# A change to a kernel

A Trainium2 kernel in Tile. Each change is traced through the code before it is run; then its result is given, and at the end why.

## The reference

~~~python
import numpy as np
def setup_inputs():
    batch, seq, dim, out_dim = 16, 1024, 512, 768
    return {
        "x": np.random.randn(batch, seq, dim).astype(np.float32),
        "gamma": np.ones(dim, dtype=np.float32),
        "weight": np.random.randn(dim, out_dim).astype(np.float32) * 0.1,
        "eps": np.float32(1e-5),
    }
def reference(x: np.ndarray, gamma: np.ndarray, weight: np.ndarray,
              eps: float) -> np.ndarray:
    rms = np.sqrt(np.mean(x ** 2, axis=-1, keepdims=True) + eps)
    x_norm = x / rms * gamma
    return np.matmul(x_norm, weight).astype(np.float32)
import numpy as _np_drawn
_drawn = setup_inputs
def setup_inputs():
    _np_drawn.random.seed(186132697)
    return _drawn()
~~~

## The kernel

This version passes the check below.

~~~python
from contextlib import ExitStack
import concourse.bass as bass
import concourse.tile as tile
from concourse import bass_utils, mybir
from concourse._compat import with_exitstack
from concourse.masks import make_identity
from concourse import _compat as _cc
_cc.warn_once_per_call_stack = lambda *a, **k: None
if hasattr(_cc, "log"):
    _cc.log.warn_once_per_call_stack = lambda *a, **k: None
F32 = mybir.dt.float32
BF16 = mybir.dt.bfloat16
AF = mybir.ActivationFunctionType
@with_exitstack
def kernel_body(
    ctx: ExitStack,
    tc: tile.TileContext,
    x: bass.AP,
    gamma: bass.AP,
    weight: bass.AP,
    eps: float,
    out: bass.AP,
):
    nc = tc.nc
    P = 128
    x = x.flatten_outer_dims()
    out = out.flatten_outer_dims()
    N, D = x.shape
    _, O = out.shape
    K = D // P
    NT = N // P
    NP = NT // 2
    XG, OG = 16, 8
    AHEAD = 20
    WIDE = 512
    def stretches(group, parts):
        first, size, i = {}, {}, 0
        for g in range(NT // group):
            for n in parts.get(g, [group]):
                for t in range(i, i + n):
                    first[t], size[t] = i, n
                i += n
        return first, size
    last = NT // OG - 1
    x_first, x_size = stretches(XG, {0: [2, 2, 4, 8], **{g: [8, 8] for g in (1, 4, 5, 6, 7)}})
    o_first, o_size = stretches(OG, {0: [2, 2, 4], 1: [4, 4], last: [4, 4]})
    def rows(ap, i, n):
        base, t = (x_first[i], x_size[i]) if i < XG else (i - i % XG, XG)
        return ap[base * P:(base + t) * P, :].rearrange("(p t) d -> p t d", t=t)[:, i - base:i - base + n, :]
    singles = ctx.enter_context(tc.tile_pool(name="singles", bufs=1))
    xin = ctx.enter_context(tc.tile_pool(name="xin", bufs=2))
    xbp = ctx.enter_context(tc.tile_pool(name="xb", bufs=4))
    junk = ctx.enter_context(tc.tile_pool(name="junk", bufs=2))
    stats = ctx.enter_context(tc.tile_pool(name="stats", bufs=4))
    xt_pool = ctx.enter_context(tc.tile_pool(name="xt", bufs=4))
    quad_in = ctx.enter_context(tc.tile_pool(name="quad_in", bufs=2))
    quad_out = ctx.enter_context(tc.tile_pool(name="quad_out", bufs=2))
    tpsum = ctx.enter_context(tc.tile_pool(name="tpsum", bufs=2, space=bass.MemoryType.PSUM))
    opsum = ctx.enter_context(tc.tile_pool(name="opsum", bufs=3, space=bass.MemoryType.PSUM))
    outp = ctx.enter_context(tc.tile_pool(name="out", bufs=3))
    x_tiles, xb_tiles, tp_tiles, rstd_of, xT_tiles, o_tiles, norm_sums = {}, {}, {}, {}, {}, {}, {}
    def held(tiles, group, i, n=1):
        return tiles[i // group][:, i % group:i % group + n, :]
    def load(i):
        if i // XG not in x_tiles:
            x_tiles[i // XG] = xin.tile([P, XG, D], F32, name="xt")
        nc.sync.dma_start(out=held(x_tiles, XG, i, x_size[i]), in_=rows(x, i, x_size[i]))
    starts = [i for i in range(NT) if x_first[i] == i]
    def load_until(i):
        while starts and starts[0] < i:
            load(starts.pop(0))
    def cast(i, engine, n=1):
        if i // 2 not in xb_tiles:
            xb_tiles[i // 2] = xbp.tile([P, 2, D], BF16, name="xb")
        engine.tensor_copy(out=xb_tiles[i // 2][:, i % 2:i % 2 + n, :], in_=held(x_tiles, XG, i, n))
    def square(i, ssq):
        jk = junk.tile([P, D], BF16, name="jk")
        nc.scalar.activation(out=jk, in_=held(x_tiles, XG, i)[:, 0, :], func=AF.Square, accum_out=ssq)
    def root(i, n, ssq):
        rms = stats.tile([P, 4], F32, name="rms")
        nc.scalar.activation(out=rms[:, :n], in_=ssq[:, :n], func=AF.Sqrt, scale=1.0 / D, bias=eps_sb)
        rstd = stats.tile([P, 4], F32, name="rstd")
        nc.vector.reciprocal(out=rstd[:, :n], in_=rms[:, :n])
        for t in range(n):
            rstd_of[i + t] = rstd[:, t:t + 1]
    def norms(i, n):
        ssq = stats.tile([P, 4], F32, name="ssq")
        for t in range(n):
            square(i + t, ssq[:, t:t + 1])
        root(i, n, ssq)
    def norms_by_four(j):
        if j % 2:
            norm_sums[j] = stats.tile([P, 4], F32, name="ssq")
        ssq = norm_sums[j - (j + 1) % 2]
        for t in range(2):
            square(2 * j + t, ssq[:, 2 * (1 - j % 2) + t:2 * (1 - j % 2) + t + 1])
        if j % 2 == 0:
            root(2 * j - 2, 4, ssq)
        elif j == NP - 1:
            root(2 * j, 2, ssq)
    def transpose_word(j, t, h):
        if j not in tp_tiles:
            tp_tiles[j] = tpsum.tile([P, 2, 2, P], F32, name="tp")
        words = xb_tiles[j].rearrange("p a d -> p (a d)").bitcast(F32)
        lo = t * (D // 2) + h * P
        nc.tensor.transpose(out=tp_tiles[j][:, t, h, :], in_=words[:, lo:lo + P], identity=ident_f)
    def evac(j, t=0, n=2):
        if j not in xT_tiles:
            xT_tiles[j] = xt_pool.tile([P, 2, 2, P, 2], BF16, name="xT")
        src = tp_tiles.pop(j).rearrange("p t h m -> p t (h m)").bitcast(BF16)
        dst = xT_tiles[j].rearrange("p t h m c -> p t (h m c)")
        nc.vector.tensor_copy(out=dst[:, t:t + n, :], in_=src[:, t:t + n, :])
    def transpose_tile(i):
        for h in range(2):
            transpose_word(i // 2, i % 2, h)
        evac(i // 2, i % 2, 1)
    B = 32
    quads, quad_moves = {}, []
    def quad_of(j):
        return j // 2 if (2 * j) % XG >= XG - 4 and 2 * j >= XG else None
    def cast_quad(q):
        quads[q] = quad_in.tile([P, 4, D], BF16, name="xq")
        nc.gpsimd.tensor_copy(out=quads[q], in_=held(x_tiles, XG, 4 * q, 4))
        turned = quad_out.tile([P, 4, 2, P, 2], BF16, name="xTq")
        for n in range(2):
            xT_tiles[2 * q + n] = turned[:, 2 * n:2 * n + 2]
        words = quads.pop(q).rearrange("p t d -> p (t d)").bitcast(F32).rearrange("p (a w) -> p a w", w=P)
        out_words = turned.rearrange("p t h m c -> p (t h m c)").bitcast(F32).rearrange("p (a m) -> p a m", m=P)
        for tokens in range(0, P, B):
            for features in range(0, P, B):
                quad_moves.append((out_words[features:features + B, :, tokens:tokens + B],
                                   words[tokens:tokens + B, :, features:features + B]))
    def move_quad(n):
        for _ in range(min(n, len(quad_moves))):
            dst, src = quad_moves.pop(0)
            nc.vector.transpose(out=dst, in_=src)
    def scale(engine, dst, src, r):
        if engine is nc.scalar:
            nc.scalar.mul(out=dst, in_=src, mul=r)
        else:
            nc.vector.tensor_single_scalar(out=dst, in_=src, scalar=r, op=mybir.AluOpType.mult)
    def accumulator():
        return opsum.tile([P, 2, WIDE], F32, name="ops").rearrange("p a b -> p (a b)")
    def out_tile(i):
        if i // OG not in o_tiles:
            o_tiles[i // OG] = outp.tile([P, OG, O], F32, name="ot")
        return o_tiles[i // OG][:, i % OG, :]
    def store(i):
        first, n = o_first[i], o_size[i]
        if i == first + n - 1:
            nc.sync.dma_start(out=rows(out, first, n), in_=held(o_tiles, OG, first, n))
    def matmul(i, k, acc, lo, hi):
        nc.tensor.matmul(out=acc[:, lo:hi], lhsT=xT_tiles[i // 2][:, i % 2, k // 2, :, k % 2], rhs=w_bf[:, k, lo:hi],
                         start=(k == 0), stop=(k == K - 1))
    def matmuls(i, acc, ks, feed=None):
        for k in ks:
            matmul(i, k, acc, 0, WIDE)
            if feed:
                feed()
            matmul(i, k, acc, WIDE, O)
    def finish_tile(i, acc, engine):
        scale(engine, out_tile(i), acc[:, :O], rstd_of[i])
        store(i)
    def feeder(pairs, gaps, alone=False):
        queue = [(j, t, h) for j in pairs for t in range(2) for h in range(2)]
        calls = iter(gaps)
        def feed():
            for _ in range(next(calls)):
                j, t, h = queue.pop(0)
                transpose_word(j, t, h)
                if alone and h == 1:
                    evac(j, t, 1)
                elif (t, h) == (1, 1):
                    evac(j)
        return feed
    with tc.manual_schedule():
        g_row = singles.tile([2, P, 2], F32)
        nc.scalar.dma_start(out=g_row, in_=gamma.rearrange("(h w c) -> h w c", w=P, c=2))
        nc.scalar.preload_act_table(AF.Sqrt)
        wv = weight.rearrange("(h w c) o -> w h (c o)", w=P, c=2)
        w_f32 = singles.tile([P, K, O], F32)
        def load_weights(h):
            nc.sync.dma_start(out=w_f32[:, 2 * h:2 * h + 2, :].rearrange("p c o -> p (c o)"), in_=wv[:, h, :])
        load_until(2)
        load_weights(0)
        load_weights(1)
        load_until(2 * XG)
        for _ in range(20):
            nc.sync.drain()
        warm = singles.tile([P, WIDE], BF16)
        nc.vector.memset(warm, 0.0)
        eps_sb = singles.tile([P, 1], F32)
        nc.vector.memset(eps_sb, float(eps))
        ident_f = singles.tile([P, P], F32)
        make_identity(nc, ident_f)
        spare = accumulator()
        def warm_up(n):
            for _ in range(n):
                nc.tensor.matmul(out=spare[:, :WIDE], lhsT=warm[:, :P], rhs=warm, start=True, stop=True)
        w_bf = singles.tile([P, K, O], BF16)
        def weights(k, engine, lo=0, hi=O):
            scale(engine, w_bf[:, k, lo:hi], w_f32[:, k, lo:hi], g_sb[:, k % 2, k // 2:k // 2 + 1])
        warm_up(6)
        gp = tpsum.tile([P, 2, 2], F32, name="tp")
        for c in range(2):
            nc.tensor.transpose(out=gp[:, c, :], in_=g_row[:, :, c], identity=ident_f[:2, :2])
        g_sb = singles.tile([P, 2, 2], F32)
        nc.vector.tensor_copy(out=g_sb, in_=gp)
        cast(0, nc.gpsimd)
        cast(1, nc.gpsimd)
        cast(2, nc.gpsimd, 2)
        norms(0, 2)
        warm_up(4)
        transpose_tile(0)
        transpose_tile(1)
        warm_up(2)
        weights(0, nc.vector, 0, WIDE)
        weights(0, nc.vector, WIDE, O)
        weights(1, nc.scalar)
        acc = [accumulator() for _ in range(2)]
        for i in range(2):
            matmuls(i, acc[i], [0, 1])
        weights(2, nc.vector)
        weights(3, nc.scalar)
        norms(2, 2)
        cast(4, nc.gpsimd)
        cast(5, nc.gpsimd)
        matmuls(0, acc[0], [2, 3])
        finish_tile(0, acc[0], nc.scalar)
        matmuls(1, acc[1], [2, 3], feeder([1], [2, 2], alone=True))
        finish_tile(1, acc[1], nc.vector)
        cast(6, nc.gpsimd, 2)
        mid, one, two, both = ([0, 0, 1, 1, 0, 1, 1, 0], [1, 1, 0, 1, 1, 0, 0, 0], [1, 0, 1, 0, 1, 0, 1, 0],
                               [1, 1, 1, 1, 1, 1, 1, 1])
        for j in range(1, NP):
            load_until((2 * j + AHEAD + XG - 1) // XG * XG)
            if j + 3 < NP and quad_of(j + 3) is None:
                cast(2 * j + 6, nc.gpsimd, 2)
            if (2 * j + 2) % XG == 0 and 2 * j + 2 < NT:
                cast_quad((2 * j + 2 + XG - 4) // 4)
            elif 2 * j >= XG:
                move_quad(3)
            if j < 4:
                norms(2 * j + 2, 2)
            if 3 <= j < NP - 2:
                norms_by_four(j + 2)
            if j < 3:
                feed = feeder([j + 1], mid if j == 1 else one, alone=j == 1)
            elif j == 3:
                feed = feeder([4, 5], both)
            elif j + 2 < NP and quad_of(j + 2) is None:
                feed = feeder([j + 2], two)
            else:
                feed = None
            for i, engine in ((2 * j, nc.scalar), (2 * j + 1, nc.vector)):
                a = accumulator()
                matmuls(i, a, range(K), feed)
                finish_tile(i, a, engine)
_INS = ['x', 'gamma', 'weight', 'eps']
_OUTS = [((16, 1024, 768), 'float32')]
_NUMBERS = {'eps': 9.999999747378752e-06}
def kernel(**inputs):
    import numpy as _np
    import concourse.bacc as _bacc
    import concourse.tile as _tile
    from concourse import mybir as _mybir
    from concourse.bass_utils import run_bass_kernel_spmd as _run
    nc = _bacc.Bacc("TRN2", target_bir_lowering=False, num_devices=1)
    arrays, args = {}, []
    for name in _INS:
        if name in _NUMBERS:
            args.append(_NUMBERS[name])
            continue
        a = _np.ascontiguousarray(inputs[name])
        if a.dtype.kind in "iu":
            a = a.astype(_np.int64)
        arrays[f"in_{name}_dram"] = a
        args.append(nc.dram_tensor(f"in_{name}_dram", a.shape, _mybir.dt.from_np(a.dtype), kind="ExternalInput").ap())
    for i, (shape, dtype) in enumerate(_OUTS):
        dt = _mybir.dt.from_np(_np.dtype(dtype))
        args.append(nc.dram_tensor(f"out_{i}_dram", shape, dt, kind="ExternalOutput").ap())
    with _tile.TileContext(nc) as tc:
        kernel_body(tc, *args)
    r = _run(nc, [arrays], core_ids=[0])
    got = tuple(r.results[0][f"out_{i}_dram"] for i in range(len(_OUTS)))
    return got[0]
~~~

## The check

Each version is built for the chip and then run in the instruction-level simulator with its race detector on. The run must end, and the outputs must be finite and agree with the reference within bounds. A version can fail by a data race, a semaphore race, a deadlock, NaN or inf, wrong values, a read of memory that it has not written, or a refusal by the build. The simulator fills memory that was never written with NaN and refuses most reads of bytes that still belong to an earlier tile. Tile gives a tile its slot at its first write; tiles of one tag take their slots in the order in which the code first writes them, while other ready work may be reordered; a deadlock over slots is found when the kernel is built.

## Change 1, to the kernel above

~~~diff
--- before.py
+++ after.py
@@ -61,10 +61,26 @@
     x_tiles, xb_tiles, tp_tiles, rstd_of, xT_tiles, o_tiles, norm_sums = {}, {}, {}, {}, {}, {}, {}
     def held(tiles, group, i, n=1):
         return tiles[i // group][:, i % group:i % group + n, :]
+    SPLIT, EXTRA = 79, NT
+    STAY, MOVED = [(0, 80), (96, 112)], [((80, 96), (0, 16)), ((112, 128), (64, 80))]
+    def load_split():
+        for lo, hi in STAY:
+            nc.sync.dma_start(out=held(x_tiles, XG, SPLIT)[lo:hi], in_=rows(x, SPLIT, 1)[lo:hi])
+        for (lo, hi), (a, b) in MOVED:
+            nc.sync.dma_start(out=held(x_tiles, XG, EXTRA)[a:b], in_=rows(x, SPLIT, 1)[lo:hi])
+    def store_split():
+        for lo, hi in STAY:
+            nc.sync.dma_start(out=rows(out, SPLIT, 1)[lo:hi], in_=held(o_tiles, OG, SPLIT)[lo:hi])
+    def store_moved():
+        for (lo, hi), (a, b) in MOVED:
+            nc.sync.dma_start(out=rows(out, SPLIT, 1)[lo:hi], in_=held(o_tiles, OG, EXTRA)[a:b])
     def load(i):
         if i // XG not in x_tiles:
             x_tiles[i // XG] = xin.tile([P, XG, D], F32, name="xt")
-        nc.sync.dma_start(out=held(x_tiles, XG, i, x_size[i]), in_=rows(x, i, x_size[i]))
+        n = x_size[i] - (i <= SPLIT < i + x_size[i])
+        nc.sync.dma_start(out=held(x_tiles, XG, i, n), in_=rows(x, i, n))
+        if n < x_size[i]:
+            load_split()
     starts = [i for i in range(NT) if x_first[i] == i]
     def load_until(i):
         while starts and starts[0] < i:
@@ -146,9 +162,15 @@
             o_tiles[i // OG] = outp.tile([P, OG, O], F32, name="ot")
         return o_tiles[i // OG][:, i % OG, :]
     def store(i):
+        if i == EXTRA:
+            store_moved()
+            return
         first, n = o_first[i], o_size[i]
         if i == first + n - 1:
+            n -= i == SPLIT
             nc.sync.dma_start(out=rows(out, first, n), in_=held(o_tiles, OG, first, n))
+            if i == SPLIT:
+                store_split()
     def matmul(i, k, acc, lo, hi):
         nc.tensor.matmul(out=acc[:, lo:hi], lhsT=xT_tiles[i // 2][:, i % 2, k // 2, :, k % 2], rhs=w_bf[:, k, lo:hi],
                          start=(k == 0), stop=(k == K - 1))
@@ -198,6 +220,9 @@
             for _ in range(n):
                 nc.tensor.matmul(out=spare[:, :WIDE], lhsT=warm[:, :P], rhs=warm, start=True, stop=True)
         w_bf = singles.tile([P, K, O], BF16)
+        x_tiles[EXTRA // XG] = singles.tile([P, 1, D], F32, name="xt_moved")
+        nc.gpsimd.memset(x_tiles[EXTRA // XG], 0.0)
+        o_tiles[EXTRA // OG] = singles.tile([P, 1, O], F32, name="ot_moved")
         def weights(k, engine, lo=0, hi=O):
             scale(engine, w_bf[:, k, lo:hi], w_f32[:, k, lo:hi], g_sb[:, k % 2, k // 2:k // 2 + 1])
         warm_up(6)
@@ -256,6 +281,15 @@
                 a = accumulator()
                 matmuls(i, a, range(K), feed)
                 finish_tile(i, a, engine)
+            if 2 * j + 1 == SPLIT - 4:
+                cast(EXTRA, nc.gpsimd)
+                norms(EXTRA, 1)
+            elif 2 * j + 1 == SPLIT - 2:
+                transpose_tile(EXTRA)
+            elif 2 * j + 1 == SPLIT:
+                a = accumulator()
+                matmuls(EXTRA, a, range(K))
+                finish_tile(EXTRA, a, nc.scalar)
 _INS = ['x', 'gamma', 'weight', 'eps']
 _OUTS = [((16, 1024, 768), 'float32')]
 _NUMBERS = {'eps': 9.999999747378752e-06}
~~~

### Trace

**Step 1. The hunks.**
- Hunk 1a: `SPLIT, EXTRA = 79, NT` (128). `STAY` covers partitions 0–79 and 96–111. `MOVED` sends 80–95 to 0–15 and 112–127 to 64–79 of the extra tile. Three DMA helpers are added on `nc.sync`.
- Hunk 1b: `load` drops one tile from the stretch that holds 79 and calls `load_split`. It touches tag `xt` and `xt_moved`.
- Hunk 2: `store` drops tile 79 from its stretch and calls `store_split`; `EXTRA` goes to `store_moved`. It touches `ot`, `ot_moved` and `out`.
- Hunk 3: new singles `xt_moved` [128,1,512] f32, zeroed on GpSimd, under `x_tiles[8]`, and `ot_moved` [128,1,768] f32 under `o_tiles[16]`.
- Hunk 4: cast and norms of tile 128 at j=37, transposes at j=38, matmuls and finish at j=39. It touches tags `xb`, `jk`, `ssq`, `rms`, `rstd`, `tp`, `xT`, `ops`.

**Step 2. The load.** N=16384, NT=128, NP=64. Group 4 (tiles 64–79) has parts `[8, 8]`, so the starts are 64 and 72.
- i=64: `64 <= 79 < 72` is false, n=8.
- i=72: true, n=7. The DMA writes `x_tiles[4][:, 8:15, :]`.
- `load_split` then writes column 15 on partitions 0–79 and 96–111 only.
- Every other start keeps n unchanged.

`load_until((2*j+20+15)//16*16)` gives 64 at j=22 and 80 at j=23. Load 72 is traced at j=23, after hunk 3 has created `x_tiles[8]`. The index `held(x_tiles, 16, 128)` is `x_tiles[8][:, 0:1, :]`, within shape. `rows(x, 79, 1)` has base 64, t=16, column 15, and the `MOVED` slices `[lo:hi]` pair 16 source rows with 16 destination partitions. The keys 8, 16 and pair 64 lie one past the regular ranges 0–7, 0–15 and 0–63, so nothing collides.

**Step 3. Who writes `x_tiles[4][80:96, 15, :]` and `[112:128, 15, :]`?** The writers of `x_tiles[4]` are the load at 64 (columns 0–7), the load at 72 (columns 8–14) and the two `STAY` DMAs. The two `MOVED` DMAs target `held(x_tiles, XG, EXTRA)`. The memset targets `x_tiles[EXTRA // XG]`, which is `xt_moved`. No line writes those 32 partitions × 2048 bytes under the name `x_tiles[4]`.

Tag `xt` has `bufs=2`, so group 4 takes a slot released by an earlier group, group 2 in rotation. That group wrote column 15 on all 128 partitions. The 32 partitions therefore still hold an earlier tile's bytes.

**Step 4. Who reads them?** `cast_quad` runs when `(2*j+2) % 16 == 0`. At j=31 this is 64, and q = (64+16−4)//4 = 19. The line is `nc.gpsimd.tensor_copy(out=quads[q], in_=held(x_tiles, XG, 4 * q, 4))`. With 4q=76 it reads `x_tiles[4][:, 12:16, :]` on all 128 partitions. Column 15 is included and the diff leaves this line unsliced.

A second reader follows. At j=37 `norms_by_four(39)` calls `square(78)` and `square(79)`, and `in_=held(x_tiles, XG, i)[:, 0, :]` again spans 128 partitions. The check states that the simulator refuses most reads of bytes that still belong to an earlier tile. The copy at j=31 is such a read on every schedule, because no ordering can supply a writer that does not exist. This is a fault, provided the build succeeds.

**Step 5. Space.** SBUF bytes per partition:
- xin 2×32768 = 65536; out 3×24576 = 73728.
- xb 8192, junk 2048, xt 8192, quad_in 8192, quad_out 8192.
- stats about 384 with padding.
- singles: w_f32 12288, w_bf 6144, warm 1024, ident 512, small tiles about 100.

The total is near 194,500. The new tiles add 2048+3072 = 5120, giving about 199,700. The Trainium skill, SBUF — State Buffer, puts the usable size at about 208 KiB (212,992). The margin is about 13 KiB.

PSUM: `tp` 2×1 bank plus `ops` 3×2 banks is 8 banks, and no tag is added.

**Step 6. Operand legality.** The partition-sliced accesses starting at 80, 96, 112 and 64 are all DMAs between DRAM and SBUF, same dtype, with partitions in dim 0 and a contiguous last dim. The memset and cast on GpSimd touch SBUF only. Compute on tile 128 starts at partition 0 over 128 partitions. None of these gives the build grounds to refuse.

**Step 7. Slot deadlock at build?**
- `xb` (4 slots): pairs 38 and 39 are quad pairs, so j=35 and j=36 cast nothing. At j=37 `xb[40]` and `xb[64]` are written; j=38 adds 41 and j=39 adds 42. `xb[40]` and `xb[64]` are consumed at j=38, so four slots suffice.
- `xT` (4 slots): j=36 and j=37 have `feed = None`. At j=38 `xT[40]` and `xT[64]` are written, j=39 adds 41 and releases 64, j=40 adds 42 and releases 40. At most three are live.
- `rstd` (4 slots): roots are traced at j=34 (tiles 70–73), j=36 (74–77), j=37 (128), j=38 (78–81), j=40 (82–85). At j=38 the live ones are 74–77, 128 and 78–81: three. At j=40 tile 128 is finished.
- `ssq`: j=37 allocates `norm_sums[39]` and the extra one, which its own `root` releases at once.
- `tp`: `transpose_tile(128)` comes after `evac(40)` popped pair 40, and `evac` pops key 64 straight after.
- `ops`: the extra accumulator's reader is traced directly after its matmuls.

Each slot wait points at readers earlier in program order, so no cycle forms.

**Step 8. The extra tile's own reads.** The memset covers all of `xt_moved` before the `MOVED` DMAs, and Tile orders that write-after-write. Zero rows give ssq=0, rms=sqrt(1e-5), a finite rstd and zero outputs. `cast(128)` writes `xb[64][:, 0:1]`, and `transpose_word` with t=0 reads words 0–255, exactly that half. `evac(64, 0, 1)` reads `tp[:, 0]` and writes `xT[64][:, 0]`, which is what `matmul` reads with `i % 2 = 0`. `norms(128, 1)` uses column 0 alone. All of these are written before being read.

**Step 9. The stores.** Output group 9 is tiles 72–79, n=8, reduced to 7 at i=79. `store_split` covers rows 0–79 and 96–111 of column 15, and `store_moved` covers 80–95 and 112–127 from `ot_moved` partitions 0–15 and 64–79, matching the load map. The DRAM rows are disjoint and complete. The stale token rows reach only their own output rows of tile 79, which are never stored, so the final values would be right if the read were tolerated.

**Step 10. Forecast.** Space, operands and slots give the build no cause to refuse or deadlock. The output mapping is correct. The one fault is the full-partition read of `x_tiles[4]` column 15, first by the GpSimd copy in `cast_quad(19)` at j=31 and again by `square(79)` at j=37. Partitions 80–95 and 112–127 there are unwritten under that tile and hold an earlier group's data. The run is expected to stop at that copy with a refused read of another tile's bytes.

Verdict before the run: it reads memory that it has not written, or goes out of bounds (chance of passing: 4 in 100).

### Result

The version read memory that it had not written, or went out of bounds.

~~~text
RuntimeError: Attempt to read data for sbuf tensor xt_1050 (id: 167) accessed memory that's potentially conflicting with
  - xt_468 (line 79, id: 77)
~~~

## Trying a fix

Steps 3 and 4 found this: `xt_1050`, id 167, is the tile being read, likely `x_tiles[4]`; `xt_468`, id 77, line 79, is the earlier owner. Column 15 needs its own defined bytes. One full-partition memset before the `STAY` loads serves both `cast_quad(19)` and `square(79)`.

~~~diff
--- before.py
+++ after.py
@@ -65,4 +65,5 @@
     STAY, MOVED = [(0, 80), (96, 112)], [((80, 96), (0, 16)), ((112, 128), (64, 80))]
     def load_split():
+        nc.gpsimd.memset(held(x_tiles, XG, SPLIT), 0.0)
         for lo, hi in STAY:
             nc.sync.dma_start(out=held(x_tiles, XG, SPLIT)[lo:hi], in_=rows(x, SPLIT, 1)[lo:hi])
~~~

The memset writes all 128 partitions of column 15, and Tile orders both `STAY` DMAs after it. Zero rows stay finite and are never stored. The new risk is GpSimd waiting at j=23 for the slot's old readers; the squares of tile 47, traced at j=21, are the last, so no cycle forms. No space is added. A fault in the extra tile's later path could still have been hidden, though its slots and output rows look sound. Chance of passing: 90 in 100.

The patched version passed the check.

The run confirms that the check passes with column 15 zeroed first; it does not show which reader was refused, and the patched version was not run on a chip. The patch gives the refused bytes a writer under the new tile and keeps the whole split. It changes no output row that is stored, so it only quiets the check. Both `STAY` loads now wait for GpSimd, because the memset also writes the 96 partitions that they fill.

## Why change 1 failed

The deciding rule comes from the check: most reads of bytes that still belong to an earlier tile are refused, whatever becomes of the result. Before the change, the load at tile 72 had n=8 and wrote column 15 of `x_tiles[4]` on all 128 partitions, which protected both readers.

By the code only the checker objects: stale tokens reach only their own rows of tile 79, which `store_split` skips (chip not run).

The trace in hindsight. Steps 3 and 4 decided it and hold.

Step 5 is false in "small tiles about 100": `g_row` [2,128,2] f32 alone takes 1024 bytes on a partition. The total is about 200,600, not "about 199,700", and the margin about 12 KiB, not 13. The finding stands.

The message names an earlier `xt` tile but not its group, and it leaves open whether the copy at j=31 was the refused read.

The pass of the patched version bears out, for the simulator, the findings of steps 5 to 9 on space, operands, slots, the extra tile and the store map. No second fault showed.

To carry over. When a change narrows a load to some partitions of a tile in a rotating slot, list every reader of that tile and check that each partition it spans is written under the new tile. For this check, rows whose results are later discarded count too.
